# A change to a kernel

A Trainium2 kernel in raw Bass. Each change is traced through the code before it is run; then its result is given, and at the end why.

## The inputs

From the reference program:

~~~python
D_MODEL = 1024
BATCH = 1
SEQ = 1024
DEPTH = 2
CHUNK = 64
HEAD_DIM = 64
GROUP_WIDTH = D_MODEL // 4
N_HEADS = GROUP_WIDTH // HEAD_DIM
ROPE_THETA = 10000.0
NEG_INF = -1e30
A_PREV_CHUNKS = 8
REL_CLIP = 128
MLA_NOPE_DIM = HEAD_DIM
MLA_ROPE_DIM = HEAD_DIM // 2
MLA_V_DIM = HEAD_DIM
MLA_Q_RANK = 192
MLA_KV_RANK = 128
Q_BLOCK = 128
SWA_WINDOW = 128
SWA_PREV_CHUNKS = SWA_WINDOW // CHUNK
SWA_KV_HEADS = 2
MEM_LEN = 256
MEM_HEADS = 4
SPLIT_WIDTHS = (
    GROUP_WIDTH, GROUP_WIDTH, GROUP_WIDTH, GROUP_WIDTH,
    MLA_Q_RANK, MLA_KV_RANK, MLA_ROPE_DIM, GROUP_WIDTH,
    GROUP_WIDTH, SWA_KV_HEADS * HEAD_DIM, SWA_KV_HEADS * HEAD_DIM, GROUP_WIDTH,
    GROUP_WIDTH, GROUP_WIDTH,
)
PROJ_WIDTH = sum(SPLIT_WIDTHS)
DEPTH_2 = 1
GRID_W = 64
N_HEADS_2 = 16
HEAD_DIM_2 = D_MODEL // N_HEADS_2
ATTN_WIDTH = N_HEADS_2 * HEAD_DIM_2
WIN_ROWS = 8
WIN_COLS = 16
Q_COLS = 16
K_COLS = 32
N_CBLK = GRID_W // Q_COLS
LRU_WIDTH = D_MODEL
LRU_BLOCKS = 16
LRU_C = 8.0
def setup_inputs(seed=0):
    out = dict(first_inputs(seed))
    for name, value in second_inputs(seed + 1).items():
        if name != "x":
            out[name + "_2"] = value
    return out
def setup_inputs(seed=0):
    import zlib
    import numpy as np
    out = dict(_drawn_inputs(seed))
    spreads = {}
    factors = {'mem': 2.896,
     'rel_bias': 7.273,
     'mla_q_norm': 8.0,
     'w_uq': 3.219,
     'mla_kv_norm': 8.0,
     'swa_sinks': 8.0,
     'w_mem_kv': 2.833,
     'norm_ffn1_2': 6.227,
     'norm_mix_2': 6.011,
     'lru_b_gates_2': 4.571,
     'q_norm_2': 8.0,
     'k_norm_2': 8.0,
     'rel_pos_bias_2': 27.309,
     'norm_ffn2_2': 25.14,
     'conv_b_2': 5.188}
    for name, (base, spread) in spreads.items():
        noise = np.random.default_rng([zlib.crc32(name.encode()), seed]).standard_normal(out[name].shape)
        drawn = base * np.exp(spread * noise) if base else spread * noise
        out[name] = __import__('jax').numpy.asarray(drawn.astype(out[name].dtype))
    for name, factor in factors.items():
        out[name] = (out[name] * factor).astype(out[name].dtype)
    return out
~~~

## The kernel

This version passes the check below. Parts that the changes do not touch are left out, as marked.

~~~python
from contextlib import ExitStack
import numpy as np
import concourse.bass as bass
from concourse import mybir
F32 = mybir.dt.float32
I32 = mybir.dt.int32
HI = mybir.dt.float16
LO = mybir.dt.bfloat16
HI_MAX = 65504.0
ACT = mybir.ActivationFunctionType
ALU = mybir.AluOpType
AX = mybir.AxisListType
P = 128
D = 1024
T = 1024
KT = D // P
TT = T // P
HALF = 512
LAYERS = 2
# ... lines 20 to 67 left out
        s.branch, s.pair, s.n, s.units, s.chunks, s.place = branch, pair, len(out), [], [[], []], {}
# ... lines 69 to 90 left out
        for pair in range(2):
# ... lines 92 to 102 left out
def mixer_window(i):
    first = max(i - 1, 0)
# ... lines 105 to 111 left out
        u.bias = NA_AT[0 if i == 0 else 2 if i == EIGHTHS - 1 else 1]
        units.append(u)
    return units
LAYER_SLOTS = layer_slots()
NSLOT = len(LAYER_SLOTS)
# ... lines 117 to 120 left out
    use = [0, 0]
# ... lines 122 to 141 left out
def branch_of(branch):
    first = min(s.n for s in LAYER_SLOTS if s.branch == branch)
# ... lines 144 to 162 left out
def layer_tables():
    place, ends, steps, panels, panel_at, last_piece = {}, {}, {}, [], {}, {}
    for l in range(LAYERS):
        for phase in ["pre", *BRANCHES]:
# ... lines 167 to 172 left out
            first, slots = (-1, 1) if phase == "pre" else branch_of(phase)
# ... lines 174 to 198 left out
MIX_TURNS = 8
# ... lines 200 to 244 left out
PIECE, PIECE_ENDS, MIX_SHARE, PANEL_AT, MIX_PANELS = mix_tables()
MIX_PANEL = {x: n for n, x in enumerate(MIX_PANELS)}
def panel_last_piece(name, i):
    return PIECE[("gate3" if name == "gates" else name), i, 1]
LAYER_TILES = {**{f"o{n}": 4 * (n // 2) + n % 2 for n in range(8)}, "var": 2, "mean": 3}
TILE_SECTIONS = [("ln", LAYERS, (0,) * 4 + (1,) * 4 + (2, 3)), ("rms1", 1, (3,)), ("gu1", FT // 2, 4), ("down1", 2, 4),
# ... lines 251 to 271 left out
    base, per = TILE_BASE[section]
    return turn * per[t % 4] + (base[t % 4] + t // 4)
def panels_before(section, turn, n):
    base, per = PANEL_BASE[section]
# ... lines 276 to 282 stand in the diff
        def sb(name, shape, dt=F32):
            return ctx.enter_context(nc.sbuf_tensor(name, shape, dt))
        def sem(name):
            return ctx.enter_context(nc.semaphore(name))
        XT = sb("residual", [P, KT * T])
        XP = sb("operand", [P, 2, KT * T], HI)
        RAW = sb("panel_raw", [P, 2, 1024])
# ... lines 290 to 293 left out
        ones = sb("ones", [P, P])
        LC = sb("layer_cols", [P, LAYERS, NL_COLS])
# ... lines 296 to 300 left out
        NM = sb("neg_max", [P, 8])
        RS = sb("row_sum", [P, 8])
        ES = sb("sink_exp", [P, 4])
        RI = sb("row_inv", [P, 8])
# ... lines 305 to 310 stand in the diff
            return ARE[:, start:start + cols]
        def parts(start, cols):
            v = arena(start, cols)
            return v.bitcast(HI)[:, 0:cols], v.bitcast(LO)[:, cols:2 * cols]
        R1 = [arena(8192 + 1024 * t, 1024) for t in range(6)]
        AQ, AK, AV = (R1[0], R1[4]), (R1[1], R1[5]), arena(10240, 2048)
        QN = (R1[0].bitcast(HI), R1[1].bitcast(LO))
        UR, KVN, BV = R1[2], (R1[3].bitcast(HI)[:, 0:T], R1[3].bitcast(LO)[:, T:2 * T]), arena(12288, 2048)
        MEMRAW = arena(8192, 2048)
        BRAW_K = XT[:, 5 * T:6 * T]
# ... lines 321 to 328 left out
        MV = arena(28672, 512)
        PTL = [STAT[:, 0:T], STAT[:, T:2 * T]]
        GATES = [arena(1024 * t, 1024) for t in range(8)]
        GATE = {"a0": 0, "a1": 1, "c0": 2, "c1": 3, "b0": 4, "b1": 5, "m0": 6, "m1": 7}
# ... lines 333 to 339 stand in the diff
        BSQ = BQ[0:3]
        BVAR = [BQ[3], BK[3]]
        BINV, BTMP = BQ[0:2], BQ[2]
        XH, XL = XP[:, 0], XP[:, 1].bitcast(LO)
# ... lines 344 to 350 left out
        QM, KM, VM, GB = ([XT[:, n * T:(n + 1) * T], arena(8192 + n * T, T)] for n in range(4))
        BE = [XT[:, 4096:4096 + 2 * NA_COLS], arena(12288, 2 * NA_COLS)]
        NT = XT[:, 7168:8192]
# ... lines 354 to 357 left out
        MEPS = XT[:, 4096 + 2 * NA_COLS:5120 + 2 * NA_COLS]
        ROOT_COLS = tiny[:, 56:64]
# ... lines 360 to 366 left out
        PS = ctx.enter_context(nc.psum_tensor("pair", [P, 4096], F32))
# ... lines 368 to 385 left out
        tile_ready = [sem(f"tile_ready{s}") for s in range(4)]
        tile_taken = [sem(f"tile_taken{s}") for s in range(4)]
# ... lines 388 to 413 left out
        mem_split = sem("mem_split")
        rope_b_done = sem("rope_b_done")
        guess = sem("rsqrt_guess")
        sums_ready = sem("sums_ready")
# ... lines 418 to 424 stand in the diff
        mix_root_ready = sem("mix_root_ready")
        mix_root_turned = sem("mix_root_turned")
        gate_b_made = sem("gate_b_made")
        gate_r_made = sem("gate_r_made")
# ... lines 429 to 475 left out
        def opened(engine, sems):
            for x in sems:
                engine.sem_inc(x, 1)
        block = ctx.enter_context(nc.Block())
        layer_t = LAYER_TILES
        def tview(base, k):
            return base[:, k * T:(k + 1) * T]
# ... lines 483 to 550 left out
        def piece_kept(engine, name, i, halves=(0, 1)):
# ... lines 552 to 555 left out
        def _(sp):
            def panel(section, turn, n, src, cols=1024):
                s = panel_slot(section, n)
                sp.wait_ge(panel_split[s], panels_before(section, turn, n) + 1)
                sp.dma_start(RAW[:, s, 0:cols], src).then_inc(panel_loaded[s], 16)
# ... lines 561 to 591 left out
            def residual_back(l, tiles):
                for k in tiles:
                    src = io["xT"][:, k, :] if l == 0 else spill[k]
                    sp.dma_start(tview(XT, k), src).then_inc(x_back[k], 16)
            for l in range(LAYERS):
# ... lines 597 to 603 left out
                else:
# ... lines 605 to 610 left out
                    for k in range(KT):
                        sp.wait_ge(affine_done, (l - 1) * KT + k + 2)
                        sp.dma_start(spill[k], tview(XT, k)).then_inc(layer_spilled, 16)
# ... lines 614 to 642 left out
            def bias(j):
# ... lines 644 to 654 left out
            sp.wait_ge(tile_taken[3], tiles_before("down1", 2, 3))
# ... lines 656 to 658 left out
            sp.wait_ge(x_split, 8 * LAYERS + 16)
            bias(0)
            for j in range(MIX_TURNS):
                if j > 0:
                    sp.wait_ge(mix_max, 2 * TT * j)
                if j + 1 < MIX_TURNS:
                    bias(j + 1)
                else:
# ... lines 667 to 669 left out
                    for k in (0, 1, 2, 4, 5, 6, 7):
                        sp.dma_start(tview(XT, k), spill[k]).then_inc(refilled[k], 16)
# ... lines 672 to 674 left out
            with sp.Fori(0, 2) as i:
                for j in range(4):
                    sp.wait_ge(tile_taken[j], tiles_before("down2", i, j) + 1)
                    sp.dma_start(io["out"][i, j], XT[:, bass.ds((i * 4 + j) * T, T)]).then_inc(stored, 16)
            sp.wait_ge(stored, 16 * 8)
        @block.gpsimd
        def _(pool):
            steps = [0]
            def chained(ins):
                steps[0] += 1
                ins.then_inc(pool_step, 1)
                pool.wait_ge(pool_step, steps[0])
# ... lines 687 to 690 left out
            def panel(section, turn, n, cols, used, home=None):
# ... lines 692 to 696 left out
                pool.sem_inc(pool_waited, 1)
                chained(nc.gpsimd.tensor_scalar(hi[:, 0:cols], RAW[:, s, 0:cols], HI_MAX, -HI_MAX, ALU.min, ALU.max))
                nc.gpsimd.tensor_tensor(lo[:, 0:cols], RAW[:, s, 0:cols], hi[:, 0:cols], ALU.subtract).then_inc(panel_split[s], 1)
            def tile_done(section, turn, t):
                return tile_ready[t % 4], tiles_before(section, turn, t) + 1
            def turn_before(section, turn, t):
                base, per = TILE_BASE[section]
                return tile_ready[t % 4], turn * per[t % 4] + (base[t % 4] + t // 4 + 1 - per[t % 4])
            def layer_panel(n):
# ... lines 706 to 712 stand in the diff
                        used = tile_done("ln", k, layer_t[f"o{4 * int(last[1]) + 3}"])
                    elif last == "ak0":
                        used = first_key_ready, k + 1
                    else:
                        d = LPIECE[LPANEL_LAST[last, k]]
                        used = dense_ready[d % 2], d // 2 + 1
                panel("layers", 0, n, 256 * 4 if name[0] == "p" else LAYER_COLS.get(name, 1024), used)
            def scale(n, group):
# ... lines 721 to 733 left out
            for l in range(LAYERS):
# ... lines 735 to 745 left out
                for g in range(2):
                    scale(l * NSLOT, g)
                for s in LAYER_SLOTS:
                    n = l * NSLOT + s.n
                    for part in range(4):
                        if s.n + 1 < NSLOT:
                            if part == (2 if s.branch == "c" else 1):
                                scale(n + 1, 0)
                                if LAYER_SLOTS[s.n + 1].branch != "b":
                                    scale(n + 1, 1)
                            if part == 3 and LAYER_SLOTS[s.n + 1].branch == "b":
                                scale(n + 1, 1)
# ... lines 758 to 763 left out
            def ffn(idx):
# ... lines 765 to 777 left out
                pool.wait_ge(tile_ready[2], tiles_before(f"gu{idx}", FT // 2, 2))
# ... lines 779 to 791 left out
            pool.wait_ge(*tile_done("ln", LAYERS - 1, layer_t["o7"]))
# ... lines 793 to 806 left out
            def bias(j):
# ... lines 808 to 817 left out
            def scale(n):
# ... lines 819 to 848 left out
        def _(pe):
            opened(pe, [*tile_ready, down_used])
            def acquire(section, turn, t):
                pe.wait_ge(tile_taken[t % 4], tiles_before(section, turn, t))
# ... lines 853 to 863 left out
            ALL = slice(0, P)
            def across(dst, w, mov, nk):
                for c in range(0, T, HALF):
                    for k in range(nk):
                        last = product(dst[:, c:c + HALF], pick(w, ALL, slice(k * P, (k + 1) * P)),
                                       pick(mov, ALL, slice(k * T + c, k * T + c + HALF)), k == 0, k == nk - 1)
                return last
            def plain(dst, stat, mov, k0=0, k1=P, first=True, last=True):
                for c in (0, HALF):
                    m = nc.tensor.matmul(dst[:, c:c + HALF], stat[k0:k1], mov[k0:k1, c:c + HALF], start=first, stop=last)
                return m
# ... lines 875 to 877 left out
            def layer_piece(name, l, c):
# ... lines 879 to 883 left out
                if name[:2] == "ss":
                    pe.wait_ge(squares_b, 3 * l + 3)
                    if name == "ss_kv":
                        nc.tensor.matmul(dst, ones[:], BSQ[2][:, cc], start=True, stop=True).then_inc(done, 1)
                    else:
                        nc.tensor.matmul(dst, ones[:], BSQ[0][:, cc], start=True, stop=False)
                        yield
                        nc.tensor.matmul(dst, ones[0:64], BSQ[1][0:64, cc], start=False, stop=True).then_inc(done, 1)
# ... lines 892 to 1017 left out
            def slot_turn(n, g):
                l, s = SLOTS[n]
                pe.wait_ge(slot_scaled, PROBS_AT[n, s.groups[g][-1].i])
                for b, _, blocks in s.chunks[g]:
                    if TURNED_AT[n, g, b] > 1:
                        pe.wait_ge(slot_kept[b], TURNED_AT[n, g, b] - 1)
                    for x, (i, j) in enumerate(blocks):
# ... lines 1025 to 1027 left out
            def slot_values_of(n):
# ... lines 1029 to 1036 left out
                for i in range(0, len(s.units), 2):
                    heads = s.units[i:i + 2]
                    nk = len(heads[0].kts)
                    for j, kt in enumerate(heads[0].kts):
# ... lines 1041 to 1048 left out
            for l in range(LAYERS):
# ... lines 1050 to 1054 left out
                first = l * NSLOT
                slot_scores_of(first, 0)
                if l == 0:
                    pe.wait_ge(const_loaded, 16 * 6)
                for s in LAYER_SLOTS:
                    n = first + s.n
# ... lines 1061 to 1082 left out
                dst = acquire("ln", l, layer_t["mean"])
                pe.wait_ge(sums_ready, l + 1)
                plain(dst, ones, XSUM).then_inc(tile_ready[3], 1)
                pe.wait_ge(slot_gated, (l + 1) * NSLOT)
                var = acquire("ln", l, layer_t["var"])
                for n in range(8):
                    t = layer_t[f"o{n}"]
                    w = weights("layers", 0, LPANEL[f"p{n // 4}", l])
                    dst = acquire("ln", l, t)
                    for c in (0, 1):
                        cc = slice(c * HALF, (c + 1) * HALF)
                        pe.wait_ge(op_split, l * 9 + 8 + c)
                        for k in range(2):
# ... lines 1096 to 1109 stand in the diff
                    dst = acquire(f"gu{idx}", i, j)
                    w = weights(f"gu{idx}", i, j)
                    across(dst, w, xp, KT).then_inc(tile_ready[j], 1)
                dsts = [acquire(f"gu{idx}", 0, j) for j in range(2)]
                ws = [weights(f"gu{idx}", 0, j) for j in range(2)]
                for k in range(KT):
# ... lines 1116 to 1118 left out
                    for j in range(2):
# ... lines 1120 to 1122 left out
                        if k == KT - 1:
                            m.then_inc(tile_ready[j], 1)
# ... lines 1125 to 1127 left out
                plain(dst, ones, SQSUM).then_inc(tile_ready[3], 1)
# ... lines 1129 to 1132 left out
                with pe.Fori(0, 2) as i:
                    for j in range(4):
                        dst = acquire(f"down{idx}", i, j)
                        for g, (k0, nk) in enumerate(FF_GROUPS):
# ... lines 1137 to 1143 left out
                            m.then_inc(tile_ready[j] if g == 2 else down_used, 1)
# ... lines 1145 to 1225 left out
            pe.wait_ge(tile_taken[0], tiles_before("down1", 2, 0))
# ... lines 1227 to 1234 left out
            pe.wait_ge(sq_used, U0 + 8)
            plain(dst, ones, STAT[:, 0:T]).then_inc(tile_ready[2], 1)
# ... lines 1237 to 1268 left out
            def last_out(n):
# ... lines 1270 to 1274 left out
                m.then_inc(tile_ready[t % 4], 1)
# ... lines 1276 to 1279 left out
        def _(act):
            steps = [0]
            def chained(ins):
                steps[0] += 1
                ins.then_inc(act_step, 1)
                act.wait_ge(act_step, steps[0])
# ... lines 1286 to 1288 left out
            for k in range(KT):
                if k == 2:
                    act.wait_ge(panel_loaded[0], 16)
                nc.scalar.dma_start(tview(XT, k), io["xT"][:, k, :]).then_inc(x_loaded[k], 16)
# ... lines 1293 to 1295 left out
            def ready(section, turn, t):
                act.wait_ge(tile_ready[t % 4], tiles_before(section, turn, t) + 1)
                return PP[t % 4]
            def inverse_root(v, y, section, turn, t):
                act.wait_ge(tile_taken[t % 4], tiles_before(section, turn, t) + 1)
                nc.scalar.activation(y, v, ACT.Abs_reciprocal_sqrt).then_inc(guess, 1)
            def gain(n, k):
                if k >= 2:
                    act.wait_ge(x_split, 8 * LAYERS + 8 * n + k - 1)
                nc.scalar.activation(GAINED[k % 2], tview(XT, k), ACT.Copy, scale=SC[:, 8 * n + k:8 * n + k + 1]).then_inc(gained, 1)
            def gained_square(n, k):
                gain(n, k)
                nc.scalar.activation(SQT[k], tview(XT, k), ACT.Square).then_inc(square_made, 1)
            def keep_layer(at):
                for piece in LPIECE_ENDS.get(at, ()):
# ... lines 1311 to 1320 left out
                    if name[1] == "g":
# ... lines 1322 to 1326 left out
                        nc.scalar.activation(g, src, ACT.Tanh, scale=0.5).then_inc(gate_tanh, 1)
# ... lines 1328 to 1372 left out
            def slot_exponents(n, g):
# ... lines 1374 to 1377 left out
                for u in s.groups[g] if s.branch == "b" else s.units:
# ... lines 1379 to 1381 left out
                    nc.scalar.activation(p, p, ACT.Exp, bias=NM[:, b:b + 1], scale=-1.0,
# ... lines 1383 to 1392 left out
            def tables(n):
# ... lines 1394 to 1397 left out
                chained(nc.scalar.activation(cos, cos, ACT.Sin, scale=-1.0, bias=RC[:, 2:3]))
                nc.scalar.activation(sin, sin, ACT.Sin, scale=RC[:, 4 + n:5 + n]).then_inc(rope_tab, 1)
            for l in range(LAYERS):
# ... lines 1401 to 1405 left out
                for s in LAYER_SLOTS:
                    n = l * NSLOT + s.n
                    nxt = LAYER_SLOTS[s.n + 1].branch if s.n + 1 < NSLOT else None
                    for part in range(4):
# ... lines 1410 to 1425 left out
                        if 4 * s.n + part == roots:
                            for i, name in enumerate(("ss_q", "ss_kv")):
                                layer_piece_kept(act, name, l)
                                nc.scalar.activation(BINV[i], BVAR[i], ACT.Abs_reciprocal_sqrt).then_inc(guess, 1)
                for k in range(KT):
# ... lines 1431 to 1442 stand in the diff
                                         scale=LC[:, l, k:k + 1], bias=LC[:, l, 8 + k:9 + k]).then_inc(affine_done, 1)
                    if l == LAYERS - 1:
                        act.wait_ge(affine_done, l * 8 + k + 2)
                        gained_square(0, k)
            def square(x, k, parity):
                act.wait_ge(sq_used, k + (U0 - 1))
                nc.scalar.activation(SQ[parity], x, ACT.Square).then_inc(sq_ready, 1)
            def ffn(idx):
                inverse_root(SIL[0], ROOT, f"rms{idx}", 0, 3)
                with act.Fori(0, FT // 2) as i:
                    for j in range(2):
                        act.wait_ge(tile_taken[2 * j], tiles_before(f"gu{idx}", i, 2 * j) + 1)
                        nc.scalar.activation(SIL[j], AF[j], ACT.Silu).then_inc(silu_made[j], 1)
            ffn(1)
            e8 = tiny[:, 0:16].rearrange("p (m d) -> p m d", m=8)
# ... lines 1458 to 1460 left out
            chained(nc.scalar.activation(e8, e8, ACT.Exp, scale=-1.0))
            nc.scalar.activation(e8, e8, ACT.Ln, bias=1.0).then_inc(decay_in, 1)
            for k in range(KT):
                i, j = divmod(k, 4)
                act.wait_ge(tile_taken[j], tiles_before("down1", i, j) + 1)
                nc.scalar.dma_start(spill[k], tview(XT, k)).then_inc(spilled, 16)
                gain(1, k)
                square(tview(XT, k), k, k % 2)
            def keep(at):
                for piece in PIECE_ENDS.get(at, ()):
# ... lines 1471 to 1474 left out
                    if name == "gb":
                        g = GB[i % 2][:, cc]
                        piece_kept(act, name, i, (c,))
                        nc.scalar.activation(g, g, ACT.Tanh, scale=0.5).then_inc(gate_b_made, 1)
# ... lines 1479 to 1484 left out
                    if name == "ga":
                        piece_kept(act, name, i, (c,))
                        nc.scalar.activation(SGA[c], SGA[c], ACT.Tanh, scale=0.5).then_inc(gate_a_made, 1)
# ... lines 1488 to 1498 left out
                    else:
                        g = int(name[4])
                        m = nc.scalar.activation((RF, IF, RB, IB)[g][:, cc], src, ACT.Sigmoid, bias=MCA[:, i, 5 + g:6 + g])
# ... lines 1502 to 1510 left out
            def mix_guess(n, i):
                piece_kept(act, ("ssq", "ssk")[n], i)
                nc.scalar.activation(STAT[:, 0:T], NT, ACT.Abs_reciprocal_sqrt).then_inc(guess, 1)
            def decays(d, j):
# ... lines 1515 to 1519 left out
                nc.scalar.activation(r, r, ACT.Tanh, scale=DECA[:, j, 2 + d:3 + d]).then_inc(lru_a, 1)
# ... lines 1521 to 1556 left out
            for j in range(MIX_TURNS):
                more, last = j + 1 < MIX_TURNS, j == MIX_TURNS - 1
                for p in range(TT):
                    n = j * TT + p
                    for part in range(4):
# ... lines 1562 to 1571 left out
                        if (p, part) == (2, 2) and last:
                            act.wait_ge(y_ready, j)
                            nc.scalar.dma_start(tview(XT, 3), spill[3]).then_inc(refilled[3], 16)
# ... lines 1575 to 1590 left out
            for t in range(8):
                act.wait_ge(tile_taken[out_tile(t) % 4], tiles_before("out", 0, out_tile(t)) + 1)
# ... lines 1593 to 1595 left out
        def _(dve):
            steps = [0]
            V_ = nc.vector
            def chained(ins):
                steps[0] += 1
                ins.then_inc(dve_step, 1)
                dve.wait_ge(dve_step, steps[0])
# ... lines 1603 to 1605 left out
            def tt(out, a, b, op):
                return V_.tensor_tensor(out, a, b, op)
            def stt(out, a, s, b, op0, op1):
                return V_.scalar_tensor_tensor(out=out, in0=a, scalar=s, in1=b, op0=op0, op1=op1)
            def ready(section, turn, t):
                dve.wait_ge(tile_ready[t % 4], tiles_before(section, turn, t) + 1)
                return PP[t % 4]
# ... lines 1613 to 1621 left out
            def variance(v, section, turn, t, n, eps):
                V_.tensor_scalar(v, ready(section, turn, t)[:, :], 1.0 / n, eps, ALU.mult, ALU.add)\
                  .then_inc(tile_taken[t % 4], 1)
            def refine(v, y, tmp, n_guess):
                dve.wait_ge(guess, n_guess)
# ... lines 1627 to 1632 left out
            def slot_row_max(n, g):
# ... lines 1634 to 1638 left out
                for u in units:
                    b = 4 * (n % 2) + u.i
                    dve.sem_inc(dve_waited, 1)
                    m = V_.tensor_tensor_reduce(out=probs_of(n, s, u), in0=score_cols(s, u), in1=bias_of(s, u),
                                                scale=-1.0, scalar=3e38, op0=ALU.add, op1=ALU.min, accum_out=NM[:, b:b + 1])
# ... lines 1644 to 1652 left out
            def slot_invert(n, g):
# ... lines 1654 to 1659 left out
                V_.reciprocal(RI[:, c], RS[:, c]).then_inc(slot_inverse, 1)
            def slot_keep(n, g):
                _, s = SLOTS[n]
                for b, c0, blocks in s.chunks[g]:
                    if b == 1:
# ... lines 1665 to 1668 left out
                        V_.tensor_copy(PTL[g][:, c0:c0 + w], TRB[1][:, 0:w]).then_inc(slot_kept[1], 1)
# ... lines 1670 to 1690 left out
            def keep_layer(at):
                for piece in LPIECE_ENDS.get(at, ()):
                    name, l, c = piece
                    cc = slice(c * HALF, (c + 1) * HALF)
                    if name[0] == "o":
# ... lines 1696 to 1699 left out
                        x = tview(XT, k)[:, cc]
                        stt(x, x, ALPHA, src, ALU.mult, ALU.add).then_inc(free, 1)
                        if k > 0:
                            d = LPIECE[piece]
                            dve.wait_ge(free, d // 2 + 1)
                            m = tt(XSUM[:, cc], (tview(XT, 0) if k == 1 else XSUM)[:, cc], x, ALU.add)
# ... lines 1706 to 1709 left out
                    elif name[:2] == "ss":
                        src, free = layer_piece_ready(dve, piece)
                        i = int(name == "ss_kv")
                        V_.tensor_scalar(BVAR[i][:, cc], src, 1.0 / (Q_RANK, P)[i], 1e-6, ALU.mult, ALU.add).then_inc(free, 1)
                    elif name[1] == "g":
                        src, free = layer_piece_ready(dve, piece)
                        g = GATES[GATE[name[0] + name[2]]][:, cc]
# ... lines 1717 to 1719 left out
            def normalise(l, step):
                if step in (0, 3):
                    dve.wait_ge(guess, l * 3 + 1 + step // 3)
# ... lines 1723 to 1731 left out
                elif step == 6:
                    dve.wait_ge(cols_loaded, 16 * LAYERS)
# ... lines 1734 to 1738 left out
                elif step == 9:
                    dve.wait_ge(b_normed, 3 * l + 3)
                    chained(V_.tensor_scalar(QN[0][:, 0:T], BRAW[0], HI_MAX, -HI_MAX, ALU.min, ALU.max))
                elif step == 10:
                    V_.tensor_scalar(QN[0][0:64, T:2 * T], BRAW[1][0:64], HI_MAX, -HI_MAX, ALU.min, ALU.max).then_inc(b_normed_hi, 1)
# ... lines 1744 to 1748 left out
                elif step == 13:
                    chained(V_.tensor_scalar(KVN[0], BRAW[2], HI_MAX, -HI_MAX, ALU.min, ALU.max))
                elif step == 14:
                    tt(KVN[1], BRAW[2], KVN[0], ALU.subtract).then_inc(kv_split, 1)
# ... lines 1753 to 1786 stand in the diff
                    rope_step(at - 2)
                for name, wait in ROPE_WAIT:
                    step = at - kept_at(l, name) - wait
                    if 0 <= step < 3:
                        rotate(l, name, step)
                chain = kept_at(l, "ss_kv") + 2
                if chain <= at < chain + 13:
# ... lines 1794 to 1801 stand in the diff
                    normalise(l, 13 + at - c0 - 1)
                if at in (b0 + 2, b0 + 3):
                    half = at - b0 - 2
                    mm = slice(half * T, (half + 1) * T)
                    if half == 0:
                        dve.wait_ge(mem_loaded, 16 * (l + 1))
                    chained(V_.tensor_scalar(MEMP[0][:, mm], MEMRAW[:, mm], HI_MAX, -HI_MAX, ALU.min, ALU.max))
# ... lines 1809 to 1814 left out
                for k in range(4):
                    if at == b0 + 8 + 4 * k:
# ... lines 1817 to 1820 left out
                        split_operand(k, GATES[GATE[OUT_ORDER[k]]])
                if at == b0 + 36:
                    dve.wait_ge(slot_gated, first_slot(l, "b") + 8)
                    split_operand(4, GATES[GATE["b0"]])
                if at == m0:
                    dve.wait_ge(slot_gated, first_slot(l, "m"))
                    split_operand(5, GATES[GATE["b1"]])
                if at == m0 + 18:
                    dve.wait_ge(slot_gated, first_slot(l, "m") + 4)
                    split_operand(6, GATES[GATE["m0"]])
                if at == m0 + 27:
                    dve.wait_ge(slot_gated, first_slot(l, "m") + 6)
                    split_operand(7, GATES[GATE["m1"]], slice(0, HALF))
# ... lines 1834 to 1838 left out
            def rope_step(step):
                pos, k_, r_ = CK, CQ[0], CQ[1]
                n, i = divmod(step - 1, 7)
                if step == 0:
                    dve.wait_ge(const_loaded, 16 * 6)
                    dve.wait_ge(positions_loaded, 16)
                    chained(V_.tensor_copy(pos, CV.bitcast(I32)))
                elif i == 0:
                    chained(V_.tensor_scalar(r_, pos, RC[:, n:n + 1], None, ALU.mult))
                elif i == 1:
                    chained(V_.tensor_scalar(k_, r_, 1.0 / (2 * np.pi), None, ALU.mult))
                elif i == 2:
                    chained(V_.tensor_scalar(k_, k_, MAGIC, -MAGIC, ALU.add, ALU.add))
                elif i < 6:
                    chained(stt(r_, k_, -(C1, C2, C3)[i - 3], r_, ALU.mult, ALU.add))
                else:
                    V_.tensor_scalar((SIN64, SIN32)[n], r_, PI, -PI, ALU.min, ALU.max).then_inc(rope_arg, 1)
                    dve.wait_ge(rope_arg, n + 1)
            for l in range(LAYERS):
                restart()
                if l == 0:
                    for k in range(KT):
                        dve.wait_ge(x_loaded[k], 16)
# ... lines 1862 to 1867 stand in the diff
                for p in range(2):
                    for i in range(2):
                        m = V_.tensor_scalar(negsink[:, p, 2 * i:2 * i + 2], LC[:, l, 19 + p:22 + p:2], -1.0, None, ALU.mult)
                chained(m)
                keep_layer((l, -1, 0))
                first = l * NSLOT
                slot_row_max(first, 0)
                for g in range(2):
                    slot_invert(first, g)
                for s in LAYER_SLOTS:
                    n = first + s.n
# ... lines 1879 to 1900 left out
                    if nxt == "b":
                        slot_invert(n + 1, 1)
                    keep_layer((l, s.n, 3))
                    layer_background(l, s, 3)
# ... lines 1905 to 1912 stand in the diff
                        chained(m)
# ... lines 1914 to 1923 stand in the diff
                    if k < KT:
                        tt(tview(XT, k), tview(XT, k), LNY, ALU.mult).then_inc(scaled, 1)
                    if k >= 2:
                        if l == LAYERS - 1:
                            split_gained(0, k - 2)
                        else:
                            dve.wait_ge(affine_done, l * 8 + k)
                            split_x(k - 2, tview(XT, k - 2))
            H0 = 8 * LAYERS
            def add_square(k, parity):
                dve.wait_ge(sq_ready, k + (8 * LAYERS + 1))
                tt(STAT[:, 0:T], STAT[:, 0:T], SQ[parity], ALU.add).then_inc(sq_used, 1)
                dve.wait_ge(sq_used, k + (U0 + 1))
            def ffn(idx):
                add_squares(idx)
                variance(SIL[0], f"rms{idx}", 0, 3, D, 1e-6)
                refine(SIL[0], ROOT, AF[0], 3 * LAYERS + 1 + (17 if idx == 2 else 0) + (idx == 2))
                with dve.Fori(0, FT // 2) as i:
                    restart()
                    for j in range(2):
                        g = ready(f"gu{idx}", i, 2 * j)
                        tt(AF[j], g[:, :], ROOT, ALU.mult).then_inc(tile_taken[2 * j], 1)
                        u = ready(f"gu{idx}", i, 2 * j + 1)
                        dve.wait_ge(silu_made[j], i + (FT // 2 * (idx - 1) + 1))
                        tt(AF[j], u[:, :], SIL[j], ALU.mult).then_inc(tile_taken[2 * j + 1], 1)
                        dve.wait_ge(tile_taken[2 * j + 1], tiles_before(f"gu{idx}", i, 2 * j + 1) + 1)
# ... lines 1950 to 1952 left out
                if idx == 1:
                    restart()
                    chained(V_.memset(STAT[:, 0:T], 0.0))
                    for k in range(KT):
                        i, j = divmod(k, 4)
                        x = tview(XT, k)
                        stt(x, ready("down1", i, j)[:, :], 0.5, x, ALU.mult, ALU.add).then_inc(tile_taken[j], 1)
                        split_gained(1, k)
                        add_square(k, k % 2)
                else:
                    with dve.Fori(0, 2) as i:
                        for j in range(4):
                            x = XT[:, bass.ds((i * 4 + j) * T, T)]
                            stt(x, ready("down2", i, j)[:, :], 0.5, x, ALU.mult, ALU.add).then_inc(tile_taken[j], 1)
            ffn(1)
            V_.tensor_scalar(in_order(XC), by_eighth(ready("rmsm", 0, 2)), 1.0 / D, 1e-6, ALU.mult, ALU.add)\
              .then_inc(tile_taken[2], 1)
            dve.wait_ge(tile_taken[2], tiles_before("rmsm", 0, 2) + 1)
            dve.wait_ge(spilled, 16 * KT)
            chained(V_.tensor_scalar(MEPS, XC, 1e-6, None, ALU.mult))
            dve.wait_ge(guess, 3 * LAYERS + 2)
# ... lines 1974 to 1977 left out
            chained(V_.tensor_scalar(SC[:, 24:25], SC[:, 24:25], HD ** -0.5, None, ALU.mult))
            dve.wait_ge(decay_in, 1)
            lam = MCA[:, :, 9:11]
            e8 = tiny[:, 0:16].rearrange("p (m d) -> p m d", m=8)
            m8 = tiny[:, 40:56].rearrange("p (m d) -> p m d", m=8)
            chained(V_.tensor_scalar(m8, lam, -1.0, 0.0, ALU.mult, ALU.max))
            chained(tt(m8, m8, e8, ALU.add))
            V_.tensor_scalar(DECA[:, :, 0:2], m8, -LRU_C, None, ALU.mult)
            chained(V_.tensor_scalar(DECA[:, :, 2:4], m8, LRU_C, None, ALU.mult))
            V_.memset(XR[:, 0:2], 0.0)
            chained(V_.memset(XR[:, 2 + T:3 + T], 0.0))
# ... lines 1989 to 1994 left out
            def mix_refine(n, i, step):
                y, tmp = STAT[:, 0:T], STAT[:, T:2 * T]
                if step == 0:
                    dve.wait_ge(guess, 3 * LAYERS + 2 + 2 * i + n + 1)
# ... lines 1999 to 2028 left out
            def lru(d, i, step):
# ... lines 2030 to 2033 left out
                elif step == 1:
                    dve.wait_ge(lru_a, 2 * i + d + 1)
                    if d == 0:
                        last = PIECE["gate3", i, 1]
                        dve.wait_ge(mix_piece_ready[last % 3], last // 3 + 1)
# ... lines 2039 to 2044 left out
                else:
                    o, a_, b_ = (r, AD, g) if d == 0 else (r[:, ::-1], AD[:, ::-1], g[:, ::-1])
                    V_.tensor_tensor_scan(out=o, data0=a_, data1=b_, initial=0.0, op0=ALU.mult, op1=ALU.add).then_inc(lru_scanned, 1)
# ... lines 2048 to 2064 left out
            def row_max(n):
# ... lines 2066 to 2069 left out
                for h in range(2):
                    b = 2 * (n % 2) + h
                    dve.sem_inc(dve_waited, 1)
                    V_.tensor_tensor_reduce(out=mix_probs_at(n, h), in0=mix_scores_at(n, h), in1=mix_bias(j, p, h),
                                            scale=-1.0, scalar=3e38, op0=ALU.add, op1=ALU.min,
                                            accum_out=NM[:, b:b + 1]).then_inc(mix_max, 1)
            def invert(n):
                b = 2 * (n % 2)
                dve.wait_ge(mix_probs, 2 * n + 2)
                V_.reciprocal(RI[:, b:b + 2], RS[:, b:b + 2]).then_inc(mix_inverse, 1)
# ... lines 2080 to 2208 left out
            for n in range(9):
                if n < 8:
                    x = tview(XT, n)
                    t = out_tile(n)
                    tt(x, ready("out", 0, t)[:, :], x, ALU.add).then_inc(tile_taken[t % 4], 1)
# ... lines 2214 to 2271 left out
    return np.concatenate(out, axis=2).reshape(8, 2, P, NA_COLS).transpose(0, 2, 1, 3)
# ... lines 2273 to 2278 left out
    return np.concatenate(out, axis=1).astype(np.float32)
# ... lines 2280 to 2328 left out
~~~

## The check

Each version is built for the chip and then run in the instruction-level simulator with its race detector on. The run must end, and the outputs must be finite and agree with the reference within bounds. A version can fail by a data race, a semaphore race, a deadlock, NaN or inf, wrong values, a read of memory that it has not written, or a refusal by the build. The simulator fills memory that was never written with NaN and refuses most reads of bytes that still belong to an earlier tile.

## Change 1, to the kernel above

~~~diff
--- before.py
+++ after.py
@@ -276,7 +276,7 @@
     return turn * (per // 2) + (base + n) // 2
 def panel_slot(section, n):
     return (PANEL_BASE[section][0] + n) % 2
-U0 = 3 * LAYERS
+U0 = LAYERS
 def build(nc, io):
     ctx = ExitStack()
     with ctx:
@@ -305,6 +305,7 @@
         tiny = sb("tiny", [P, 64])
         row_mean = sb("row_mean", [P, 4])
         zero = RC[:, 3:4]
+        ln_eps = tiny[:, 16:17]
         head_ones = sb("head_ones", [P, P])
         def arena(start, cols):
             assert start + cols <= ARENA, (start, cols)
@@ -333,7 +334,7 @@
         OPERAND = [R1[3], *GATES[0:7]]
         SWAPPED = {"cq0": GATES[4], "cq1": GATES[5], "ck": GATES[6], "bq1": GATES[7], "ur": GATES[7]}
         ROTATED = {"cq0": CQ[0], "cq1": CQ[1], "ck": CK, "bq1": BRAW_K, "ur": UR}
-        XSUM, EVEN, LNV, LNY, LNT = R1[0], GATES[4], GATES[7], GATES[5], GATES[6]
+        XSUM, SUM5, LNV, LNY, LNT = R1[0], GATES[4], GATES[7], GATES[5], GATES[6]
         MEMP = (R1[2].bitcast(HI), GATES[7].bitcast(LO))
         BQ, BK = [XT[:, n * T:(n + 1) * T] for n in range(4)], [XT[:, n * T:(n + 1) * T] for n in range(4, 8)]
         BRAW = BK[0:3]
@@ -418,7 +419,7 @@
         centered = sem("centered")
         sq_ready = sem("sq_ready")
         sq_used = sem("sq_used")
-        even_added = sem("even_added")
+        squares_summed = sem("squares_summed")
         out_centered = sem("out_centered")
         first_mix_query = sem("first_mix_query")
         first_mix_query_kept = sem("first_mix_query_kept")
@@ -706,7 +707,7 @@
                 name, l = LPANELS[n]
                 used = None
                 if name[0] == "p":
-                    pool.wait_ge(out_centered, l + 1)
+                    pool.wait_ge(out_centered, 2 * l + int(name[1]) + 1)
                 if n >= 2:
                     last, k = LPANELS[n - 2]
                     if last[0] == "p":
@@ -1096,14 +1097,12 @@
                             m = product(dst[:, cc], pick(w, ALL, slice((n % 4) * 256 + k * P, (n % 4) * 256 + (k + 1) * P)),
                                         pick(operand(6 + k), ALL, cc), k == 0, k == 1)
                     m.then_inc(tile_ready[t % 4], 1)
-                    if n in (3, 5, 7):
-                        k = n - 2
-                        pe.wait_ge(sq_ready, l * 8 + k + 1)
-                        plain(var, ones, GATES[k % 4], first=k == 1, last=False).then_inc(sq_used, 1)
-                pe.wait_ge(even_added, l * 3 + 3)
-                plain(var, ones, EVEN, first=False, last=False)
-                pe.wait_ge(sq_ready, l * 8 + 8)
-                plain(var, ones, GATES[3], first=False, last=True).then_inc(tile_ready[2], 1)
+                pe.wait_ge(squares_summed, l * 4 + 4)
+                plain(var, ones, SUM5, first=True, last=False).then_inc(sq_used, 1)
+                for k in (5, 6, 7):
+                    pe.wait_ge(sq_ready, l * 8 + k + 1)
+                    m = plain(var, ones, GATES[k % 4], first=False, last=k == 7)
+                m.then_inc(tile_ready[2], 1)
             X0 = 8 * LAYERS
             def ffn(idx, xbase, before=None):
                 def gu(i, j):
@@ -1431,12 +1430,10 @@
                     t = layer_t[f"o{k}"]
                     act.wait_ge(tile_taken[t % 4], tiles_before("ln", l, t) + 1)
                     if k >= 4:
-                        if k % 2:
-                            act.wait_ge(sq_used, l * 3 + (k - 3) // 2)
-                        else:
-                            act.wait_ge(even_added, l * 3 + 1)
+                        act.wait_ge(squares_summed, l * 4 + max(1, k - 4))
                     nc.scalar.activation(GATES[k % 4], tview(XT, k), ACT.Square).then_inc(sq_ready, 1)
-                inverse_root(LNV, LNY, "ln", l, layer_t["var"])
+                spread = ready("ln", l, layer_t["var"])
+                nc.scalar.activation(LNY, spread[:, :], ACT.Abs_reciprocal_sqrt, scale=1.0 / D, bias=ln_eps).then_inc(guess, 1)
                 for k in range(KT):
                     act.wait_ge(scaled, l * 8 + k + 1)
                     nc.scalar.activation(tview(XT, k), tview(XT, k), ACT.Identity,
@@ -1753,34 +1750,33 @@
             def split_gained(n, k):
                 dve.wait_ge(gained, 8 * n + k + 1)
                 (split_x_by_eighth if n == 1 else split_x)(k, GAINED[k % 2])
-            def add_even(l, k):
+            def sum_square(l, k):
                 dve.wait_ge(sq_ready, l * 8 + k + 1)
-                tt(EVEN, GATES[0] if k == 2 else EVEN, GATES[k % 4], ALU.add).then_inc(even_added, 1)
-                dve.wait_ge(even_added, l * 3 + k // 2)
+                tt(SUM5, GATES[0] if k == 1 else SUM5, GATES[k % 4], ALU.add).then_inc(squares_summed, 1)
+                dve.wait_ge(squares_summed, l * 4 + k)
             def add_squares(idx):
                 for k in range(1, KT):
                     dve.wait_ge(square_made, 8 * (idx - 1) + k + 1)
                     tt(SQSUM, SQT[0] if k == 1 else SQSUM, SQT[k], ALU.add).then_inc(square_added, 1)
                     dve.wait_ge(square_added, 7 * (idx - 1) + k)
             def center_rows(l, step):
-                for i in range(2):
+                def raw(i):
                     n = LPANEL[f"p{i}", l]
                     slot = panel_slot("layers", n)
-                    raw = RAW[:, slot].rearrange("p (m k c) -> p k m c", m=4, k=2)
-                    if step == 0:
+                    if step < 2:
                         dve.wait_ge(panel_loaded[slot], (panels_before("layers", 0, n) + 1) * 16)
-                        for k in range(2):
-                            m = V_.tensor_reduce(out=row_mean[:, 2 * i + k:2 * i + k + 1], in_=raw[:, k], axis=AX.XY, op=ALU.add)
-                    elif step == 1 and i == 0:
-                        chained(tt(row_mean[:, 0:2], row_mean[:, 0:2], row_mean[:, 2:4], ALU.add))
-                        chained(V_.tensor_scalar(row_mean[:, 0:2], row_mean[:, 0:2], -1.0 / D, None, ALU.mult))
-                    elif step == 2 + i:
-                        for k in range(2):
-                            m = V_.tensor_scalar(raw[:, k], raw[:, k], row_mean[:, k:k + 1], None, ALU.add)
-                        if i == 1:
-                            m.then_inc(out_centered, 1)
-                if step == 0:
+                    return RAW[:, slot].rearrange("p (m k c) -> p k m c", m=4, k=2)
+                if step < 2:
+                    for k in range(2):
+                        m = V_.tensor_reduce(out=row_mean[:, 2 * step + k:2 * step + k + 1], in_=raw(step)[:, k], axis=AX.XY, op=ALU.add)
                     chained(m)
+                elif step == 2:
+                    chained(tt(row_mean[:, 0:2], row_mean[:, 0:2], row_mean[:, 2:4], ALU.add))
+                    chained(V_.tensor_scalar(row_mean[:, 0:2], row_mean[:, 0:2], -1.0 / D, None, ALU.mult))
+                else:
+                    for k in range(2):
+                        m = V_.tensor_scalar(raw(step - 3)[:, k], raw(step - 3)[:, k], row_mean[:, k:k + 1], None, ALU.add)
+                    m.then_inc(out_centered, 1)
             def layer_background(l, s, part):
                 at = 4 * s.n + part
                 if l == 0 and 2 <= at < 17:
@@ -1794,8 +1790,9 @@
                     normalise(l, at - chain)
                 c0, b0, m0 = (4 * branch_of(x)[0] for x in "cbm")
                 center = kept_at(l, "o6")
-                if center <= at < center + 4:
-                    center_rows(l, at - center)
+                for step, when in enumerate((-3, -1, 0, 1, 3)):
+                    if at == center + when:
+                        center_rows(l, step)
                 if at in (c0 + 1, c0 + 2):
                     if at == c0 + 1:
                         dve.wait_ge(slot_values, first_slot(l, "c"))
@@ -1862,6 +1859,8 @@
                         split_x(k, tview(XT, k))
                 dve.wait_ge(bias_loaded, l * 16 + 16)
                 bias = BIAS.rearrange("p (h k) -> p h k", h=4)
+                if l == 0:
+                    V_.memset(ln_eps, 1e-5)
                 V_.memset(bias[0:64, :, REL_KEYS - 64:REL_KEYS], NEG)
                 chained(V_.memset(bias[64:128, :, 0:64], NEG))
                 dve.wait_ge(cols_loaded, 16 * LAYERS)
@@ -1905,8 +1904,7 @@
                 dve.wait_ge(slot_gated, first + NSLOT)
                 split_operand(7, GATES[GATE["m1"]], slice(HALF, T))
                 mean = ready("ln", l, layer_t["mean"])
-                for k in range(KT):
-                    t = layer_t[f"o{k}"]
+                def centre(k):
                     x = tview(XT, k)
                     m = stt(x, mean, -1.0 / D, x, ALU.mult, ALU.add)
                     if k < KT - 1:
@@ -1914,10 +1912,15 @@
                     else:
                         m.then_inc(tile_taken[3], 1)
                         dve.wait_ge(tile_taken[3], tiles_before("ln", l, 3) + 1)
+                centre(0)
+                for k in range(KT):
+                    t = layer_t[f"o{k}"]
+                    x = tview(XT, k)
+                    if k < KT - 1:
+                        centre(k + 1)
                     tt(x, x, ready("ln", l, t), ALU.add).then_inc(tile_taken[t % 4], 1)
-                    if k in (4, 6):
-                        add_even(l, k - 2)
-                add_even(l, 6)
+                    if 2 <= k < 6:
+                        sum_square(l, k - 1)
                 variance(LNV, "ln", l, layer_t["var"], D, 1e-5)
                 refine(LNV, LNY, LNT, l * 3 + 3)
                 for k in range(KT + 2):
~~~

### Trace

1. Hunks in order.
- `U0` goes from 6 to 2 and offsets `sq_used`.
- `ln_eps = tiny[:, 16:17]` is a new view.
- `EVEN` becomes `SUM5`, still `GATES[4]`. `even_added` becomes `squares_summed`.
- Pool's wait on `out_centered` becomes `2 * l + int(name[1]) + 1`.
- PE sends SUM5 and squares 5, 6, 7 into `var` (tile 2) after the o loop.
- ACT squares wait on `squares_summed`. ACT then reads the var tile from PSUM, with scale 1/D and bias `ln_eps`, into LNY.
- DVE gains `sum_square`, and `center_rows` is split into five steps at offsets -3, -1, 0, 1, 3.
- DVE gains a memset of `ln_eps` at l = 0.
- DVE's `centre` runs one tile ahead, with sums at k = 2..5.

2. `sq_used` counts. PE now increments once per layer, at `plain(var, ones, SUM5, ...).then_inc(sq_used, 1)`, which gives 2 after two layers. ACT's `square` waits for `k + 1`: k = 0 needs 1, k = 2 needs 3 (add 0 done), k = 7 needs 8 (adds 0 to 5 done). DVE's `add_square` waits for `k + 3`, which is 3 after the first add. PE's final wait is U0 + 8 = 10. All of these match. The layer increments precede FFN1 through the var `tile_ready[2]`, so a different increment cannot meet these waits.

3. Could a square be overwritten before it is summed? For l = 0, the DVE calls are `sum_square` 1, 2, 3, 4 at k = 2, 3, 4, 5.
- Call 1 reads GATES[0] and GATES[1].
- Call 2 reads GATES[2], call 3 reads GATES[3], and call 4 reads GATES[0], which holds square 4.
- ACT square 4 writes GATES[0] after `squares_summed` >= 1. Square 5 writes GATES[1] after 1, square 6 writes GATES[2] after 2, and square 7 writes GATES[3] after 3.
Each wait covers the last reader. At l = 1 the values start at 4 and the waits are 5, 5, 6, 7. PE waits for `l * 4 + 4` and then for sq_ready 6, 7, 8, so the sum is squares 0..4 plus 5, 6, 7. Nothing is missing or doubled.

4. Can that chain deadlock? Call 1 needs squares 0 and 1, which need tiles o0 and o1 taken; both were taken before the k = 2 call. Call 4 at k = 5 needs square 4, which needs o4 taken and call 1 done. PE no longer waits for squares inside the o loop. The chain moves forward.

5. SUM5 bytes. GATES[4] is `OPERAND[5]`. The final o matmuls read operands 6 and 7, which are GATES[5] and GATES[6]. Earlier matmuls on operand 5 precede them, and the TensorE page of the Trainium skill states that matmuls complete in program order. `ready("ln", l, t)` at k = 2 therefore covers the last reader. LNY (GATES[5]) is written only after the var tile, which is later than o7.

6. PSUM accumulation. `first=True` on SUM5 opens each half of tile 2, and `last=k == 7` ends it. The o tiles have t % 4 in {0, 1} and the mean uses tile 3, so no other group clears those banks.

7. Centring ahead. `centre(0)` comes first. At k = 0 `centre(1)` runs, then x0 += o0. At k = 6 `centre(7)` runs and increments `tile_taken[3]`. At k = 7 there is no further call. Each k < 7 call keeps the `chained(m)` that stands as context, so x is settled before its add. There are eight centrings and eight adds.

8. `center_rows`. Step 0 writes row_mean 0:2 from p0, and step 1 writes 2:4 from p1. Step 2 adds and scales. Step 3 centres p0 (count 2l + 1), and step 4 centres p1 (count 2l + 2). Pool's waits match the panel index. Does the load wait at center - 3 stall? The p0 load needs the split of the panel before it in the same slot, and that placement is in omitted lines, so it stays undecided. Releasing p0 at center + 1 instead of center + 3 only helps Pool.

9. `ln_eps`. The memset precedes a chained memset on the same in-order queue, and PE's o work follows DVE's `op_split`, so ACT sees it initialised. The printed users of `tiny` are 0:16, 40:56 and 56:64, and column 16 is outside them. Any omitted view over 16:40 cannot be judged. The [P,1] fp32 bias and PSUM source are legal for ScalarE, and 1/D plus 1e-5 is the same formula as `variance`.

10. What did the removed `inverse_root` wait give? It was `act.wait_ge(tile_taken[t % 4], ... + 1)`, so ACT started only after DVE's `variance` had finished reading tile 2. Now ACT executes `spread = ready("ln", l, layer_t["var"])`, which waits only for `tile_ready[2]`, and reads `spread[:, :]`. DVE's `variance(LNV, "ln", l, layer_t["var"], D, 1e-5)` waits for the same `tile_ready[2]` count and reads the same PSUM. The tile is 1024 fp32 columns, which is 4096 bytes or two 2 KiB banks, over all 128 partitions. Both engines begin at column 0.

11. Is there any other order between the two? Before its read, ACT's last square waits for `squares_summed` 3, and DVE is past `sum_square` 4 and the o7 add. PE's increment on the k = 7 matmul releases both. `guess` is waited on by `refine` only after `variance` was issued, and ACT does not wait for `tile_taken[2]`. Nothing separates the two reads. The PSUM page of the Trainium skill states that any two engines on one bank and quadrant at once collide, ScalarE read with VectorE read included, with an error and mostly wrong data. Disjoint outputs LNV and LNY do not help.

12. Two consequences. `tile_taken[2]` is now signalled without ACT having read. PE's next use of tile 2 needs split operands, which follow `refine` and hence `guess`, so an overwrite looks closed. Also, `guess` no longer implies that `variance` has landed in LNV. Whether `refine` reads LNV in its first instruction is in omitted lines and is not decided.

13. Weighing. The square chain, the counts, the centring order and the accumulation group all close. The unordered pair of PSUM reads occurs in both layers, and on every schedule both engines are released by one increment. The remaining doubt is whether the checker counts two reads of one bank as a conflict. By the documented rule they are one, so a race report at the layer-0 var tile is the forecast. If reads alone are tolerated, the version would pass.

Verdict before the run: it fails with a data race (chance of passing: 42 in 100).

### Result

The version failed with a data race.

~~~text
PsumBankConflict: PSUM bank conflict (core 0): Activation READ(pair) and the earlier DVE READ(pair) both use PSUM bank 4, partitions 0-31, and nothing orders them: the earlier instruction is DVE instruction #651 and engine Activation is only synchronized with DVE instructions through #650.
Prior Instruction I-23292 : DVE TensorScalarPtr wait:S[tile_ready2]>=2 out=[dt.float32@arena_set+7168:[[29200, 128], [1, 1024]]] in=[dt.float32@pair_set+2048:[[4096, 128], [1, 1024]], 0.0009765625, 0.00001] op0=AluOpType.mult reverse0=False op1=AluOpType.add reverse1=False apply_transpose=False is_tensor_scalar_addr=False is_scalar_tensor_tensor=False is_tensor_tensor_scan=False negate_second_output=False  update:S[tile_taken2]++1
Current Instruction I-19938 : ACT Activation wait:S[tile_ready2]>=2 out=[dt.float32@arena_set+5120:[[29200, 128], [1, 1024]]] in=[dt.float32@pair_set+2048:[[4096, 128], [1, 1024]], dt.float32@tiny_set+16:[[64, 128], [1, 1]], 0.0009765625, 0] func=ActivationFunctionType.Abs_reciprocal_sqrt  update:S[rsqrt_guess]++1
~~~

## Trying a fix

Steps 10 and 11 found it: DVE #651, `variance`, and ACT's root both wait only for `tile_ready2` >= 2 and read bank 4, with ACT synchronized through #650. The reads need an order. Making `variance` wait for `guess` keeps ACT's direct read and releases the tile after both.

~~~diff
--- before.py
+++ after.py
@@ -1922,5 +1922,7 @@
                     if 2 <= k < 6:
                         sum_square(l, k - 1)
+                dve.wait_ge(guess, l * 3 + 3)
                 variance(LNV, "ln", l, layer_t["var"], D, 1e-5)
+                dve.wait_ge(tile_taken[2], tiles_before("ln", l, layer_t["var"]) + 1)
                 refine(LNV, LNY, LNT, l * 3 + 3)
                 for k in range(KT + 2):
~~~

`guess` reaches 3l + 3 only when ACT has finished its PSUM read, so `variance` follows it, and `tile_taken[2]` releases the tile after both readers. ACT needs nothing more from DVE before that read, so no cycle forms. The second wait settles LNV before `refine`, whose left-out body may read it first. What remains is a second fault hidden by the first: an omitted user of `tiny` column 16, or a panel wait in `center_rows` that comes too early. Chance of passing: 85 in 100.

The patched version passed the check.

The run passed and confirms the forecast; the patched version was not run on a chip. The patch cures the fault: ACT reads the tile first, DVE second. It gives up any overlap of the two reads, on different banks too. No run tests the added `tile_taken[2]` wait alone, and the forecast rests its need on the left-out body of `refine`. A wait by ACT on `tile_taken[2]` before its read is another place to mend.

## Why change 1 failed

The deciding rule is on the PSUM page of the Trainium skill: accesses by two engines to one bank and quadrant must be ordered, reads against reads included. Before the change, `inverse_root` held ACT until `variance` had raised `tile_taken`, and gave it LNV in SBUF to read.

A chip would be harmed where the reads overlap. The page reports the error on 20 of 20 executes of its overlapping streams, with mostly wrong data. This kernel on a chip is not run.

The trace in hindsight. Step 10 decided the case by naming the lost `tile_taken` wait, and step 11 found no other order; both hold. The message settles step 13's doubt whether two reads count as a conflict.

Step 8's load wait and step 9's other views of `tiny` rested on left-out lines. The patched version keeps both pieces of code and passes, which clears them in the simulator only. Step 5's claim about earlier readers of operand 5 also leans on left-out lines.

Step 12 left open whether `refine` reads LNV before `variance` lands. Step 13's "the version would pass" passes over that doubt. The patched version waits for `tile_taken[2]` before `refine`, so the doubt is never tested.

To carry over. When an activation is changed to read a PSUM tile directly instead of another engine's SBUF copy, check that a semaphore still orders that read against every other engine's access to the same bank and quadrant, reads included. A shared wait for the producer does not.
